# A change to a kernel

A Trainium2 kernel in raw Bass. Each change is traced through the code before it is run; then its result is given, and at the end why.

## The inputs

From the reference program:

~~~python
D_MODEL = 2048
BATCH = 1
SEQ = 256
DEPTH = 2
MIX_WIDTH = 2048
CONV_WIDTH = 1024
CONV_KERNEL = 31
MOBA_HEADS = 8
MOBA_HEAD_DIM = 128
MOBA_WIDTH = MOBA_HEADS * MOBA_HEAD_DIM
MOBA_BLOCK = 256
MOBA_TOPK = 3
MOBA_QCHUNK = 32
EVEN_IN = 3 * CONV_WIDTH + 4 * MOBA_WIDTH
DSA_HEADS = 16
DSA_HEAD_DIM = 128
DSA_WIDTH = DSA_HEADS * DSA_HEAD_DIM
Q_LORA = 512
KV_LORA = 256
IDX_HEADS = 16
IDX_DIM = 64
DSA_TOPK_MAX = 256
DSA_QCHUNK = 128
ODD_IN = Q_LORA + KV_LORA + IDX_DIM + IDX_HEADS + DSA_WIDTH
N_EVEN = (DEPTH + 1) // 2
N_ODD = DEPTH // 2
EPS = 1e-6
DEPTH_2 = 1
CHUNK = 64
GDN_HEAD_DIM = 128
GDN_WIDTH = D_MODEL // 2
GDN_HEADS = GDN_WIDTH // GDN_HEAD_DIM
SC_WIDTH = D_MODEL - GDN_WIDTH
GDN_CONV = 4
SC_CONV = 3
FFN_CONV = 3
N_MEM = 256
XATTN_HEADS = 4
XATTN_HEAD_DIM = D_MODEL // XATTN_HEADS
D_FF = ((8 * D_MODEL // 3 + 255) // 256) * 256
N_MIX_IN = 4 * GDN_WIDTH + 2 * GDN_HEADS + 3 * SC_WIDTH
_drawn_inputs = setup_inputs
def setup_inputs(seed=0):
    out = dict(first_inputs(seed))
    for name, value in second_inputs(seed + 1).items():
        if name != "x":
            out[name + "_2"] = value
    return out
def setup_inputs(seed=0):
    import zlib
    import numpy as np
    out = dict(_drawn_inputs(seed))
    spreads = {}
    factors = {'even_norm': 7.387,
     'even_b_glu': 8.0,
     'even_b_dw': 5.939,
     'even_conv_ln_g': 8.0,
     'even_conv_ln_b': 8.0,
     'even_b_pw': 6.928,
     'odd_norm': 4.069,
     'odd_q_norm': 5.566,
     'odd_kv_norm': 8.0,
     'odd_ik_ln_g': 5.506,
     'odd_ik_ln_b': 6.53,
     'mix_norm_2': 3.703,
     'gdn_out_norm_2': 34.821,
     'xattn_norm_2': 8.0,
     'mem_norm_2': 8.0,
     'ffn_norm_2': 21.149,
     'final_norm_2': 7.853}
    for name, (base, spread) in spreads.items():
        noise = np.random.default_rng([zlib.crc32(name.encode()), seed]).standard_normal(out[name].shape)
        drawn = base * np.exp(spread * noise) if base else spread * noise
        out[name] = jnp.asarray(drawn.astype(out[name].dtype))
    for name, factor in factors.items():
        out[name] = (out[name] * factor).astype(out[name].dtype)
    return out
~~~

## The kernel

This version passes the check below. Parts that the changes do not touch are left out, as marked.

~~~python
from contextlib import ExitStack, contextmanager
import numpy as np
import concourse.bass as bass
from concourse import mybir
F32 = mybir.dt.float32
F32R = mybir.dt.float32r
ACT = mybir.ActivationFunctionType
ALU = mybir.AluOpType
AX_X = mybir.AxisListType.X
P = 128
T = 256
TT = T // P
D = 2048
KT = D // P
EPS = 1e-6
NEG = -1.0e30
CW = 1024
CT = CW // P
TAPS = 31
HEADS = 8
MOBA_SCALE = DSA_SCALE = 128 ** -0.5
TAKEN = -3.0e38
DSA_HEADS = 16
Q_LORA, KV_LORA = 512, 256
QT, CKT = Q_LORA // P, KV_LORA // P
IDX_HEADS, IDX_DIM = 16, 64
DSA_TOPK = T // 4
GH = 8
CHUNK = 64
N_MEM = 256
XH = 4
X_SCALE = (D // XH) ** -0.5
XT = D // XH // P
D_FF = 5632
FT = D_FF // P
# ... lines 36 to 42 stand in the diff
RING = 2
LAG = 3
ACC = 2
STG = 4
PAD = 4
class Seg:
    def __init__(self, name, units, kt, staged=False, wide=False):
        self.name, self.units, self.kt, self.staged, self.wide = name, units, kt, staged, wide
        self.gated = name in ("e_gt", "e_gt1", "e_agate", "o_gate0", "o_gate1", "g_z")
        self.paired = staged or self.gated or name in ("e_k", "e_q", "o_iq", "o_q", "g_c", "x_q", "x_k")
        self.kq = kt // 4
        self.k0 = 8 if name in ("e_out", "g_out") else 0
        self.per_chunk = 2 if wide else max(2, 2 * KT // kt)
def segments():
    s = [Seg("e_gt", 4, 16), Seg("e_val", 4, 16, True), Seg("e_gt1", 4, 16), Seg("e_val1", 4, 16, True), Seg("e_k", 8, 16),
         Seg("e_q", 8, 16), Seg("e_v", 8, 16, wide=True), Seg("e_bgate", 8, 16),
         Seg("e_agate", 8, 16), Seg("e_pw", 8, 8, True), Seg("e_out", 16, 16, wide=True),
         Seg("o_small", 7, 16), Seg("o_gate0", 8, 16), Seg("o_iq", 8, 4),
         Seg("o_gate1", 8, 16), Seg("o_q", 16, 4), Seg("o_out", 16, 16, wide=True),
         Seg("g_qkv", 24, 16, True), Seg("g_ab", 1, 16), Seg("g_z", 8, 16),
         Seg("g_c", 8, 16), Seg("g_h", 8, 16, True), Seg("g_b", 8, 16, True),
         Seg("g_out", 16, 16, wide=True),
         Seg("x_k", 16, 16), Seg("x_v", 16, 16, wide=True), Seg("x_q", 16, 16), Seg("x_out", 16, 16, wide=True)]
    for p, (_, tiles) in enumerate(FFN_PARTS):
        s += [Seg(f"f_up{p}", 2 * tiles, 16, True), Seg(f"f_down{p}", 16, tiles, wide=True)]
    n = c = f = w = paired = gated = 0
    st = STG
    for g in s:
        g.n0, g.s0, g.c0, g.d0, g.f0, g.w0 = n, st, c, paired, f, w
        g.chunks = (g.units + g.per_chunk - 1) // g.per_chunk
        n += g.units
        c += g.chunks
        g.g0 = gated
        gated += g.units if g.gated else 0
        paired += g.units if g.paired else 0
        st += g.units if g.staged else 0
        f += 0 if g.wide else g.units
        w += g.units // 4 if g.wide else 0
    return {g.name: g for g in s}
class Chain:
    def __init__(self, eng, sem):
        self.eng, self.sem, self.n, self.reg = eng, sem, 0, None
    def count(self):
        return self.n if self.reg is None else self.n + self.reg
    def link(self, ins):
        self.n += 1
        ins.then_inc(self.sem, 1)
        self.eng.wait_ge(self.sem, self.count())
    @contextmanager
    def loop(self, first, end, step):
        n0 = self.n
        with self.eng.Fori(first, end) as i:
            self.reg = (i - first) * step if step else None
            yield i
        assert self.n - n0 == step, f"the loop's body has {self.n - n0} links, not {step}"
        self.reg = None
        self.n = n0 + step * (end - first)
def param_rows(a):
    def row(x):
        return x.rearrange("a (m p) -> (a m) p", p=P)
    tables = [[("even_norm", row(a["even_norm"])), ("b_glu", row(a["even_b_glu"])), ("b_dw", row(a["even_b_dw"])),
               ("cln_g", row(a["even_conv_ln_g"])), ("cln_b", row(a["even_conv_ln_b"])), ("b_pw", row(a["even_b_pw"])),
               ("odd_norm", row(a["odd_norm"])), ("q_norm", row(a["odd_q_norm"])), ("kv_norm", row(a["odd_kv_norm"])),
               ("mix_norm", row(a["mix_norm_2"])), ("x_norm", row(a["xattn_norm_2"])), ("gdn_out", a["gdn_out_norm_2"])],
              [("mem_norm", row(a["mem_norm_2"])), ("ffn_norm", row(a["ffn_norm_2"])),
               ("sc_conv", a["sc_conv_2"].rearrange("a j (m p) -> (a j m) p", p=P)),
               ("ik_g", a["odd_ik_ln_g"]), ("ik_b", a["odd_ik_ln_b"])],
# ... lines 110 to 168 left out
def build(nc, a, out):
    S = segments()
# ... lines 171 to 180 left out
    KB = 1024
# ... lines 182 to 211 left out
    SCR = at[0]
    at[0] += 8 * KB + 256
    AR = at[0]
# ... lines 215 to 227 left out
    pe_pt = place("pe_pt", [P, 2, TT, T], off=SCR + 4 * KB)
    p_third = place("p_third", [P, TT, T], off=XSQ)
    small = place("small", [P, 3, 8], off=SCR + 8 * KB)
    gate = place("gate", [P, DSA_HEADS, T], off=AR)
# ... lines 232 to 309 left out
    def p_slot(a_):
        return (a_ - A_ODD) % 3 if A_ODD <= a_ < A_X else a_ % 2
# ... lines 312 to 317 left out
    ps = [nc.alloc_psum_tensor(f"ps{i}", [P, 512], F32) for i in range(8)]
    acc = ps[0:ACC]
    names = ["params_loaded", "tables_loaded", "tables_turned", "x_loaded00", "x_loaded01", "x_loaded10", "x_loaded11", "gain_loaded", "first_loaded", "first_hi", "first_lo", "consts_ready", "rows_turned", "params_ready",
# ... lines 321 to 325 left out
             "o_ready", "o_drained", "out_scaled_dve", "out_scaled_act", "stored",
# ... lines 327 to 331 left out
    sem = {n: nc.alloc_semaphore(n) for n in names}
# ... lines 333 to 343 left out
    H_GROUPS = {"conv": 0, "qe": 2, "ya": 4, "cq": 6, "cq_again": 7, "gate": 8, "gdn": 12, "xattn": 16}
# ... lines 345 to 350 left out
    def gate_tile(k):
# ... lines 352 to 364 left out
    def gated_tile(g, jj):
        to, first = {"e_gt": (sig, 0), "e_gt1": (sig, 4), "e_bgate": (bg, 0), "e_agate": (ag, 0), "o_gate0": (gate, 0), "o_gate1": (gate, 8),
# ... lines 367 to 370 left out
    def chunk_src(g, c, k):
        cols2 = g.per_chunk * P
        w1, w2 = a["even_w_in"][0], a["w_mix_in_2"][0]
        start = {"e_gt": (w1, CW), "e_val": (w1, 0), "e_gt1": (w1, CW + 4 * P), "e_val1": (w1, 4 * P),
# ... lines 375 to 379 left out
                 "o_iq": (a["odd_w_iq"][0], 0), "o_q": (a["odd_w_qb"][0], 0), "o_out": (a["odd_w_out"][0], 0),
# ... lines 381 to 397 left out
    def wide_src(g, i, b):
        where = {"e_v": (a["even_w_in"][0], 5 * CW, 0), "e_out": (a["even_w_out"][0], 0, 0), "o_out": (a["odd_w_out"][0], 0, 0),
# ... lines 400 to 470 left out
    def _(pool):
# ... lines 472 to 499 left out
        pool.wait_ge(sem["o_drained"], A_ODD + DSA_HEADS)
# ... lines 501 to 522 left out
        pool.wait_ge(sem["h_ready"], H_GROUPS["gdn"] + 4)
# ... lines 524 to 544 left out
    def pair(g, c):
        if g.name == "o_out" and c == 0:
# ... lines 547 to 571 left out
    def _(pe):
# ... lines 573 to 625 left out
        def wide_unit(g, j, cat, tiles_ready, act0, parts=range(TT), tile=None):
            n, c, q = g.n0 + j, j // 4, j % 4
            slot, group = n % WHL, g.w0 + c
            pe.wait_ge(sem["lo_ready"], n + 1)
            for t in parts:
                o, toks = pair(g, c)[t], slice(t * P, (t + 1) * P)
                if q == 0 and group >= 2:
                    pe.wait_ge(sem["emptied"], 2 * (group - 2) + t + 1)
                for kk in range(g.kq):
                    step = q * g.kq + kk
                    k = (step + g.k0) % g.kt
                    if c == 0 and t == 0:
                        if tiles_ready is not None and step % 4 == 0:
                            pe.wait_ge(sem["h_ready"], tiles_ready + step // 4 + 1)
                        if act0 is not None and k % 2 == 0:
                            pe.wait_ge(sem["act_ready"], act0 + k // 2 + 1)
                    first, end = step == 0, step == g.kt - 1
                    hi, lo = quarter(whi[slot], g, kk), quarter(wlo[slot], g, kk)
                    rows_of = cat[:, k] if tile is None else tile(k)
                    mm(o[:], rows_of[:, 0, toks], hi, start=first, stop=False)
                    mm(o[:], rows_of[:, 0, toks], lo, start=False, stop=False)
                    ins = mm(o[:], rows_of[:, 1, toks], hi, start=False, stop=end)
                if q == 3 and t == 0:
                    ins.then_inc(sem["row_ready"], 1)
            if t == TT - 1:
                ins.then_inc(sem["acc_ready"], 1)
        def wide_seg(name, cat=None, tiles_ready=None, act0=None, first=0, norm=None, rows_apart=False, tile=None):
            g = S[name]
            if rows_apart:
                for j in range(first, g.units - 4):
                    wide_unit(g, j, h_cat if cat is None else cat, tiles_ready, act0, tile=tile)
                for t in range(TT):
                    for j in range(g.units - 4, g.units):
                        wide_unit(g, j, h_cat if cat is None else cat, tiles_ready, act0, (t,), tile=tile)
                return
            for j in range(first, g.units):
                wide_unit(g, j, h_cat if cat is None else cat, tiles_ready, act0, tile=tile)
# ... lines 663 to 730 left out
        def e_values(h, a_):
            o = ps[6 + a_ % 2]
            mm(o[:, 0:T], ve[:, 0, h * P:(h + 1) * P], pe_pt[:, a_ % 2, 0, :], start=True, stop=False)
            return mm(o[:, P:T], ve[:, 1, h * P:(h + 1) * P], pe_pt[:, a_ % 2, 1, 0:P], start=False, stop=True)
# ... lines 735 to 743 left out
        def e_heads_beside(u0):
            def also(j):
# ... lines 746 to 755 left out
                if 4 <= u_ < 4 + HEADS:
# ... lines 757 to 760 left out
                    e_values(h, h).then_inc(sem["o_ready"], 1)
# ... lines 762 to 765 left out
                if u_ == 12:
                    pe.wait_ge(sem["conv_total"], 2)
                    pe.wait_ge(sem["masked"], HEADS)
                    mm(ps[3][:, 0:T], ones[:], xsq[:], start=True, stop=True).then_inc(sem["conv_var"], 1)
            return also
        seg("e_bgate", also=e_heads_beside(0))
        seg("e_agate", also=e_heads_beside(8), read="agate_read")
        seg("e_pw", tiles_ready=H_GROUPS["conv"])
        wide_seg("e_out", tiles_ready=H_GROUPS["qe"], rows_apart=True)
        turn_first(1)
        seg("o_small", norm=1)
        def key_beside(j):
            if j == 0:
                pe.wait_ge(sem["cq_sq"], 1)
                for t in range(QT):
                    mm(ps[2][:, 0:T], ones[:], osq[:, t, :], start=(t == 0), stop=(t == QT - 1))
                for t in range(CKT):
                    mm(ps[3][:, 0:T], ones[:], osq[:, QT + t, :], start=(t == 0), stop=(t == CKT - 1))
                mm(ps[4][:, 0:T], ones[0:IDX_DIM, :], ik[0:IDX_DIM, :], start=True, stop=True).then_inc(sem["cq_stat"], 1)
            if j == 2:
                pe.wait_ge(sem["ik_sq"], 1)
                mm(ps[5][:, 0:T], ones[0:IDX_DIM, :], ikt[0:IDX_DIM, :], start=True, stop=True).then_inc(sem["ik_var"], 1)
            if j == 4:
                for kt in range(TT):
                    ins = nc.tensor.transpose(ps[7][:, T + kt * IDX_HEADS:T + (kt + 1) * IDX_HEADS],
                                              iw[IW, kt * P:(kt + 1) * P], ident[IW, IW])
                ins.then_inc(sem["iw_turned"], 1)
        def index_beside(j):
            if j == 0:
                pe.wait_ge(*emptied(S["o_iq"], 8))
                pe.wait_ge(sem["iw_ready"], 1)
                pe.wait_ge(sem["ik_copied"], 16)
            for p in ((0, 1), (2,), (3, 4), (5,), (6, 7), (), (), ())[j]:
                two = (2 * p, 2 * p + 1)
                if p >= 3:
                    pe.wait_ge(sem["relu_ready"], two[1] - 5)
                for qt in range(TT):
                    for h in two:
                        r = slice(IDX_DIM * (h % 2), IDX_DIM * (h % 2) + IDX_DIM)
                        keys, c = (qt + 1) * P, qt * P
                        ins = mm(ps[2 + h % 6][:, c:c + keys], iq[r, p, qt * P:(qt + 1) * P], ik[r, 0:keys],
                                 start=True, stop=True)
                        if qt == TT - 1:
                            ins.then_inc(sem["idx_ready"], 1)
        seg("o_gate0", also=key_beside)
        seg("o_iq", H_GROUPS["cq"], rhs=cq_cat)
        seg("o_gate1", also=index_beside, read="tiles_read")
        def uk_turn(h):
            pe.wait_ge(ukv_loaded[h % UKV], 32 * (h // UKV + 1))
            if h >= 1:
                pe.wait_ge(sem["ukt_ready"], h)
            for ct in range(CKT):
                cols = slice(ct * P, (ct + 1) * P)
                ins = nc.tensor.transpose(ps[5][:, cols], ukv[:, h % UKV, 0, cols], ident[:])
            ins.then_inc(sem["uk_turned"], 1)
        def values_keys(h):
            pe.wait_ge(sem["ukt_ready"], h + 1)
            if h >= 2:
                pe.wait_ge(sem["vk_drained"], h - 1)
            o = ps[6 + h % 2]
            for kt in range(TT):
                keys = slice(kt * P, (kt + 1) * P)
                for ct in range(CKT):
                    mm(o[:, keys], ckv[:, ct, keys], ukv[:, h % UKV, 1, ct * P:(ct + 1) * P],
                       start=(ct == 0), stop=(ct == CKT - 1))
            for ct in range(CKT):
                ins = mm(o[:, T:2 * T], ukt[:, h % 2, ct * P:(ct + 1) * P], ckv[:, ct, :],
# ... lines 833 to 845 stand in the diff
            pe.wait_ge(*emptied(S["o_q"], h + 1))
            pe.wait_ge(sem["vk_drained"], h + 1)
            pe.wait_ge(sem["masked"], a_ - 1)
            for qt in range(TT):
                ins = mm(ps[2 + a_ % 2][:, span(qt)], qo[:, h, qt * P:(qt + 1) * P], vk_tile(h)[:, 1, 0:(qt + 1) * P],
                         start=True, stop=True)
            ins.then_inc(sem["scores_ready"], 1)
        def dsa_turn(h):
            a_ = A_ODD + h
            pe.wait_ge(sem["p_ready"], a_ + 1)
            pe.wait_ge(sem["pt_ready"], a_)
            for kt in range(TT):
                for qt in range(kt, TT):
                    ins = nc.tensor.transpose(ps[4][:, (kt + qt) * P:(kt + qt + 1) * P],
                                              p_half(a_, qt)[:, kt * P:(kt + 1) * P], ident[:])
            ins.then_inc(sem["pt_turned"], 1)
        def dsa_values(h):
            a_ = A_ODD + h
            pe.wait_ge(sem["pt_ready"], a_ + 1)
            if h == 0:
                pe.wait_ge(*emptied(S["o_q"], 16))
            pe.wait_ge(sem["o_drained"], a_ - 1)
            o, v = O_BANKS[h % 2], vk_tile(h)[:, 0]
            mm(o[:, 0:T], v[:, 0:P], pe_pt[:, a_ % 2, 0, :], start=True, stop=False)
            mm(o[:, P:T], v[:, P:T], pe_pt[:, a_ % 2, 1, 0:P], start=False, stop=True).then_inc(sem["o_ready"], 1)
        for s in range(DSA_HEADS + 3):
            if s < DSA_HEADS:
                dsa_scores(s)
            if 2 <= s < DSA_HEADS + 2:
                dsa_turn(s - 2)
            if s >= 3:
                dsa_values(s - 3)
            if s + V_AHEAD < DSA_HEADS:
# ... lines 879 to 887 stand in the diff
        seg("g_qkv", norm=2)
        tr = nc.tensor.transpose
        rows_ = [slice(b * CHUNK, (b + 1) * CHUNK) for b in range(P // CHUNK)]
        first, second = rows_
        def four(o, lhs, rhs):
            for i in range(4):
                ins = mm(o[:, i * P:(i + 1) * P], lhs(i), rhs(i), start=True, stop=True)
            return ins
        def chunks4(o, lhs, rhs, half=0):
            for i in range(4):
                for r in rows_:
                    c = (4 * half + i) * CHUNK
                    ins = mm(o[r, c:c + CHUNK], lhs(i, r), rhs(i, r), start=True, stop=True)
            return ins
        def turn4(o, src):
            for i in range(4):
                ins = tr(o[:, i * P:(i + 1) * P], src(i), ident[:])
            return ins
        def tile(t, hh, name):
            return lambda i: gt[2 * t + hh][name][:, i, :]
        def small(t, hh, name):
            return lambda i, r: gt[2 * t + hh][name][r, i, :]
        def eye(i, r):
            return ident[r, r]
        def ab_turn():
            pe.wait_ge(*emptied(S["g_ab"], 1))
            for t in range(TT):
                ins = tr(ps[2][:, 2 * GH * t:2 * GH * (t + 1)], ab[0:2 * GH, t * P:(t + 1) * P], ident[0:2 * GH, 0:2 * GH])
            return ins
        def cumsum():
            pe.wait_ge(sem["masks_ready"], 1)
            after(pe, "log_decay")
            lg = sm["lg"]
            for t in range(TT):
                r = lg[:, t * GH:(t + 1) * GH]
                mm(ps[3][:, t * GH:(t + 1) * GH], mat["triu"][:], r, start=True, stop=True)
                ins = mm(ps[3][:, 16 + t * GH:16 + (t + 1) * GH], ones[:], r, start=True, stop=True)
            return ins
        def l2_sum(s):
            after(pe, "l2_square", s)
            return mm(ps[4][:], ones[:], l2[:].rearrange("p a t -> p (a t)"), start=True, stop=True)
        def log_rows(t, hh):
            after(pe, "l2_scale", 7)
            if t:
                after(pe, "attn", 0, 1)
                if hh:
                    pe.wait_ge(sem["posted"], S["g_b"].s0 + 8)
            one = lambda name: lambda i: sm[name][:, t * GH + 4 * hh + i:t * GH + 4 * hh + i + 1].to_broadcast([P, P])
            four(bank_x(t, hh), one("lg"), lambda i: mat["triu"][:])
            return four(bank_y(t, hh), one("beta"), lambda i: ident[:])
        def qk(which, t, hh):
            return lambda i: qkv[:, which * GH + 4 * hh + i, t * P:(t + 1) * P]
        def gram(t, hh):
            after(pe, "beta_decay" if t else "log_diff", t, hh)
            four(bank_x(t, hh), qk(1, t, hh), qk(1, t, hh))
            return four(query_bank(t, hh), qk(1, t, hh), qk(0, t, hh))
        def a_turn(t, hh):
            after(pe, "a_t", t, hh)
            return chunks4(bank_x(t, hh), lambda i, r: gt[2 * t + hh]["AT"][r, i, r], eye)
        def pow2(t, hh):
            after(pe, "attn" if t else "low", t, hh)
            chunks4(bank_y(t, hh), small(t, hh, "LT"), small(t, hh, "L"), 0)
            return chunks4(bank_y(t, hh), small(t, hh, "L"), small(t, hh, "LT"), 1)
        def pow4(t, hh):
            after(pe, "pow2_c", t, hh)
            after(pe, "aoff", t, hh)
# ... lines 954 to 1056 left out
        for name, key in steps.of("pe", 14):
            if (name, key) == ("o_turn", (1,)):
                after(pe, "o_gate", 0)
                wide_unit(S["g_out"], 0, h_cat, H_GROUPS["gdn"], None)
            go(name, *key)
        wide_seg("g_out", tiles_ready=H_GROUPS["gdn"], first=1, norm=4)
# ... lines 1063 to 1072 left out
        def x_values(h, a_):
            for d in range(XT):
                o = ps[6 + d // 2][:, (d % 2) * T:(d % 2 + 1) * T]
                c = (XT * h + d) * P
                for kt in range(TT):
                    ins = mm(o, xv[:, kt, c:c + P], pe_pt[:, a_ % 2, kt, :], start=(kt == 0), stop=(kt == 1))
# ... lines 1079 to 1097 left out
        def head_values(h):
# ... lines 1099 to 1101 left out
            x_values(h, a_).then_inc(sem["o_ready"], 1)
# ... lines 1103 to 1115 left out
        wide_unit(x_out, 0, h_cat, H_GROUPS["xattn"], None)
        head_scores(3)
        wide_unit(x_out, 1, h_cat, H_GROUPS["xattn"], None)
        head_turn(3)
        head_values(3)
        wide_seg("x_out", tiles_ready=H_GROUPS["xattn"], first=2, rows_apart=True)
# ... lines 1122 to 1126 left out
    def _(act):
# ... lines 1128 to 1206 left out
        def split_to(n1):
            for n in range(st["split"], n1):
                g, j = seg_of_unit[n]
                split(g, j, n)
            st["split"] = max(st["split"], n1)
        def drain_to(n1):
            for n in range(st["drained"], n1):
                drain(seg_of_unit[n][0], n)
            st["drained"] = max(st["drained"], n1)
# ... lines 1216 to 1219 left out
        def seg(name, late=None, unrolled=False, tail=None):
            g = S[name]
            straight = g.units % 4 != 0 or g.name == "o_small" or unrolled or g.per_chunk > 2 or g.gated
            for j in range(g.units if straight else 4):
                split_to(g.n0 + j + 1)
                drain_to(g.n0 + j + 1 - LAG)
# ... lines 1226 to 1239 left out
        def section(name, ahead=WHL):
            drain_to(S[name].n0)
# ... lines 1242 to 1265 left out
        def wide_seg(name, beside):
            g = S[name]
            for j in range(g.units):
                split_to(g.n0 + j + 1)
                drain_to(g.n0 + j + 1 - LAG)
# ... lines 1271 to 1298 left out
        def halved_norm(k, roots, halves, g, then):
            drain_to(S[then].n0)
# ... lines 1301 to 1360 left out
        def pt_step(a_, pt, src, used, h):
            act.wait_ge(sem["pt_turned"], a_ + 1)
            if h >= 2:
                act.wait_ge(used, h - 1)
            cols = 2 * T if a_ >= A_X else P + T
            af(flat(pt[:, a_ % 2])[:, 0:cols], src[:, 0:cols], ACT.Copy).then_inc(sem["pt_ready"], 1)
        def e_heads_beside(u0):
            def also(i, b):
                u_ = u0 + 4 * i + b
                if 6 <= u_ < 6 + HEADS:
                    h = u_ - 6
                    pt_step(h, pe_pt, ps[4 + h % 2], sem["o_ready"], h)
# ... lines 1373 to 1378 left out
                if u_ == 14:
                    act.wait_ge(sem["conv_centred"], 1)
                    act.wait_ge(sem["o_ready"], HEADS)
# ... lines 1382 to 1390 left out
        drain_to(agate.n0 + 6)
# ... lines 1392 to 1394 left out
        drain_to(agate.n0 + 7)
        functions_to("e_agate", 6)
        def conv_round(q):
            act.wait_ge(sem["agate_read"], q + 1)
            h_round(H_GROUPS["conv"] + q, 1, lambda _: conv[:, 4 * q:4 * q + 4],
                    lambda _: act.wait_ge(sem["conv_silu"], 4 * q + 4), 4 * q)
        def qe_round(q):
            if q == 0:
                act.wait_ge(sem["acc_ready"], agate.n0 + 8)
                act.wait_ge(sem["o_drained"], HEADS)
            h_round(H_GROUPS["qe"] + q, 1, lambda _: qe[:, 4 * q:4 * q + 4], lambda _: None, CT + 4 * q)
        def ya_round(q):
            if q == 0:
                act.wait_ge(sem["acc_ready"], pw.n0 + 8)
            h_round(H_GROUPS["ya"] + q, 1, lambda _: ya[:, 4 * q:4 * q + 4],
                    lambda _: act.wait_ge(sem["posted"], pw.s0 + 4 * q + 4), 4 * q)
        split_to(pw.n0 + 2)
        conv_round(0)
        split_to(pw.n0 + 3)
        conv_round(1)
        section("e_pw")
        functions_to("e_agate", 8)
        seg("e_pw", lambda i, b: qe_round(4 * i + b - 1) if 4 * i + b in (1, 2) else None)
        for j in range(3):
            split_to(e_out.n0 + j + 1)
            drain_to(pw.n0 + 6 + j)
        ya_round(0)
        ya_round(1)
        wide_seg("e_out", lambda c: squares(S["e_out"], c))
        halved_norm(1, 2, 1, S["e_out"], "o_small")
        seg("o_small")
        split_to(S["o_gate0"].n0 + 2)
        drain_to(S["o_gate0"].n0)
        af(osq[:, 0:QT], cq[:], ACT.Square)
        act.wait_ge(*emptied(S["o_small"], S["o_small"].units))
        af(osq[:, QT:QT + CKT], ckv[:], ACT.Square).then_inc(sem["cq_sq"], 1)
        def key_beside(i, b):
            if 4 * i + b == 2:
                act.wait_ge(sem["cq_stat"], 1)
                af(orq[:, 0, :], ps[2][:, 0:T], ACT.Sqrt, bias=eps[:], scale=1.0 / Q_LORA)
                af(orq[:, 1, :], ps[3][:, 0:T], ACT.Sqrt, bias=eps[:], scale=1.0 / KV_LORA).then_inc(sem["cq_std"], 1)
            if 4 * i + b == 4:
                act.wait_ge(sem["ik_var"], 1)
                af(rstd[IK], ps[5][IK, 0:T], ACT.Sqrt, bias=eps[IK], scale=1.0 / IDX_DIM).then_inc(sem["ik_std"], 1)
            if 4 * i + b == 5:
                act.wait_ge(sem["cq_normed"], 1)
                af(cq_hi[:], cq[:], ACT.Copy).then_inc(sem["hhi_ready"], 1)
        def relu_step(h):
            act.wait_ge(sem["idx_ready"], h + 1)
            if h >= 2:
                act.wait_ge(sem["idx_added"], h - 1)
            af(relu[:, h % 2], ps[2 + h % 6][:, 0:P + T], ACT.Relu).then_inc(sem["relu_ready"], 1)
        def index_beside(i, b):
            j = 4 * i + b
            for h in INDEX_AT[j]:
                relu_step(h)
        seg("o_gate0", key_beside)
        seg("o_iq", tail="o_gate0")
        seg("o_gate1", index_beside)
        split_to(S["o_q"].n0 + 2)
        drain_to(S["o_q"].n0 - 2)
        split_to(S["o_q"].n0 + 3)
        act.wait_ge(sem["tiles_read"], 1)
        h_round(H_GROUPS["cq_again"], 1, lambda q: cq[:], lambda q: None)
        drain_to(S["o_q"].n0)
        functions_to("o_gate1", 6)
        def vk_copy(h):
            act.wait_ge(sem["vk_ready"], h + 1)
            if h >= VKS:
                act.wait_ge(sem["o_ready"], A_ODD + h - VKS + 1)
            af(flat(vk_tile(h)), ps[6 + h % 2][:], ACT.Copy).then_inc(sem["vk_drained"], 1)
        def ukt_copy(h):
            act.wait_ge(sem["uk_turned"], h + 1)
            if h >= 2:
                act.wait_ge(sem["vk_ready"], h - 1)
# ... lines 1470 to 1481 stand in the diff
        def gate_round(q):
            act.wait_ge(sem["o_drained"], A_ODD + 4 * q + 4)
            if q == 1:
                act.wait_ge(sem["vk_ready"], DSA_HEADS)
            if q % 2 == 0:
                act.wait_ge(sem["scores_ready"], A_ODD + 4 * q + 8)
# ... lines 1488 to 1497 stand in the diff
                ukt_copy(s + V_AHEAD + 1)
            if s in (1, 3, 5, 7):
# ... lines 1500 to 1509 stand in the diff
            gained_squares(c)
        wide_seg("o_out", mix_squares)
        drain_to(S["g_qkv"].n0)
        table_for_roots()
        square_row(S["o_out"], 0)
        act.wait_ge(sem["gained"], 7)
        square(x[:, 0, 3 * WIDE:], 1, 0, 3)
        root_of(0, "half_totalled", 2, "half_std")
        root_of(0, "half_totalled", 3, "half_std", 1)
        split_to(S["g_qkv"].n0 + 3)
        square_row(S["o_out"], 1)
        act.wait_ge(sem["gained"], 8)
        square(last_row, 1, 1, 3)
        root_of(1, "totalled", 3, "std_ready")
        root_of(1, "totalled", 4, "std_ready", 1)
        halved_rows(2, 4, S["o_out"], [row_of(x, c) for c in range(3)] + [last_row])
        def silu_behind(i, b):
            if b == 3 and not (isinstance(i, int) and i == 0):
                late_silu(i - 1)
        seg("g_qkv", silu_behind)
        ach = Chain(act, sem["act_chain"])
        t3 = lambda name, n=TT: sm[name][:].rearrange("p (t h) -> p t h", t=n)
        flat4 = lambda t: t[:].rearrange("p a t -> p (a t)")
        def ab_exp():
            act.wait_ge(sem["gdn_loaded"], 32)
            after(act, "ab_copy")
            af(t3("beta"), t3("abt")[:, :, 0:GH], ACT.Sigmoid)
            ach.link(af(sm["sp"][:], sm["at"][:], ACT.Abs))
            ach.link(af(sm["sp"][:], sm["sp"][:], ACT.Exp, scale=-1.0))
            af(sm["alog"][:], sm["alog"][:], ACT.Exp)
            return af(sm["sp"][:], sm["sp"][:], ACT.Ln, bias=1.0)
        def cum_exp():
            after(act, "cumsum")
            af(sm["gcum"][:], ps[3][:, 0:16], ACT.Copy)
            return af(sm["eg"][:], ps[3][:, 0:16], ACT.Exp)
        def to_last_exp():
            after(act, "to_last")
            return af(sm["dl"][:], sm["dl"][:], ACT.Exp)
        def l2_square(s):
            if s >= 1:
                after(act, "l2_scale", s - 1)
            else:
                act.wait_ge(sem["qkv_silu"], 6)
                after(act, "ab_turn")
            return af(l2[:], qkv[:, 2 * s:2 * s + 2, :], ACT.Square)
        def l2_root(s):
            after(act, "l2_sum", s)
            return af(l2[:].rearrange("p a t -> p (a t)"), ps[4][:], ACT.Sqrt, bias=eps[:])
        def decay_q(t, hh):
            after(act, "log_rows", t, hh)
            return af(flat4(gt[2 * t + hh]["eg"]), bank_x(t, hh)[:], ACT.Exp)
        def decay(t, hh):
            after(act, "log_diff", t, hh)
            return af(gt[2 * t + hh]["dT"][:], gt[2 * t + hh]["dT"][:], ACT.Exp)
        def copier(step, bank_, name):
            def go(t, hh):
                after(act, step, t, hh)
                return af(flat4(gt[2 * t + hh][name]), bank_(t, hh)[:], ACT.Copy)
            return go
        def small_copier(step, name):
            def go(t, hh):
                after(act, step, t, hh)
                return af(flat4(gt[2 * t + hh][name]), bank_x(t, hh)[:, 0:4 * CHUNK], ACT.Copy)
            return go
        heads = lambda v: v.rearrange("p (h c) -> p h c", h=4)
        rows_ = [slice(b * CHUNK, (b + 1) * CHUNK) for b in range(P // CHUNK)]
# ... lines 1576 to 1634 left out
        drain_to(S["g_b"].n0 + 8)
# ... lines 1636 to 1675 left out
        for j in range(x_v.units):
            split_to(x_v.n0 + j + 1)
            drain_to(x_v.n0 + j + 1 - LAG)
# ... lines 1679 to 1690 left out
        def heads_beside(v):
            for h in range(XH - 1):
                if v == XT * h + 8:
                    exp_step(A_X + h)
                if v == XT * h + 9:
                    pt_step(A_X + h, pe_pt, ps[4 + h % 2], sem["o_ready"], A_X + h)
        for j in range(16):
            split_to(S["x_q"].n0 + j + 1)
            drain_to(S["x_q"].n0 + j + 1 - LAG)
# ... lines 1700 to 1707 left out
        for q in range(3):
            split_to(S["x_out"].n0 + q + 1)
            drain_to(S["x_q"].n0 + 14 + q)
# ... lines 1711 to 1717 left out
        pt_step(A_X + 3, pe_pt, ps[5], sem["o_ready"], A_X + 3)
# ... lines 1719 to 1721 left out
        for p in range(3):
# ... lines 1723 to 1734 left out
            for j in range(down.units):
                split_to(down.n0 + j + 1)
                drain_to(down.n0 + j + 1 - LAG)
# ... lines 1738 to 1756 left out
    def _(dve):
# ... lines 1758 to 1831 left out
        def split_to(n1):
            for n in range(st["split"], n1):
                g, j = seg_of_unit[n]
                split(g, j, n)
            st["split"] = max(st["split"], n1)
# ... lines 1837 to 2013 left out
        def mask_step(a_, bias, scale, bank_=None):
            dve.wait_ge(sem["scores_ready"], a_ + 1)
            if a_ >= 2:
                dve.wait_ge(sem["pt_turned"], a_ - 2 if A_ODD <= a_ < A_X else a_ - 1)
# ... lines 2018 to 2036 left out
        def e_heads_beside(u0):
            taps = conv_taps(220, 7)
            def also(i, b):
# ... lines 2040 to 2048 left out
                if 7 <= u_ < 7 + HEADS:
                    h = u_ - 7
                    dve.wait_ge(sem["o_ready"], h + 1)
# ... lines 2052 to 2074 left out
        h_rest(H_GROUPS["conv"], 0, conv[:, 0:4])
        split_to(pw.n0 + 3)
        h_rest(H_GROUPS["conv"], 1, conv[:, 4:8])
        section("e_pw")
        seg("e_pw", lambda i, b: h_rest(H_GROUPS["qe"], 4 * i + b - 1, qe[:, 16 * i + 4 * b - 4:16 * i + 4 * b], CT)
# ... lines 2080 to 2083 left out
        for q in range(2):
            h_rest(H_GROUPS["ya"], q, ya[:, 4 * q:4 * q + 4])
# ... lines 2086 to 2088 left out
        def key_beside(i, b):
# ... lines 2090 to 2112 left out
            if 4 * i + b == 6:
                dve.wait_ge(sem["hhi_ready"], H_GROUPS["cq"] + 1)
# ... lines 2115 to 2118 left out
                    .then_inc(sem["iw_ready"], 1)
        def index_add(h):
            dve.wait_ge(sem["relu_ready"], h + 1)
            if h:
                dve.wait_ge(sem["idx_added"], h)
            for qt in range(TT):
                w = iwt[:, qt, h:h + 1]
                total_, score = isum[:, span(qt)], relu[:, h % 2, span(qt)]
                if h == 0:
                    ins = nc.vector.tensor_scalar(total_, score, w, None, ALU.mult)
                else:
                    ins = stt(total_, score, w, total_, ALU.mult, ALU.add)
            ins.then_inc(sem["idx_added"], 1)
        def index_beside(i, b):
            j = 4 * i + b
            for h in INDEX_AT[j]:
                index_add(h)
            if j == 7:
                dve.wait_ge(sem["idx_added"], IDX_HEADS)
                ch.link(tt(iwork[:], isum[:], causal[:], ALU.add))
                top_k(3)
        rounds = [0]
        def top_k(n1):
            for r in range(rounds[0], n1):
                qt = r % 2
                ch.link(nc.vector.max(top8[:, qt, :], iwork[:, span(qt)]))
                ch.link(nc.vector.match_replace(out=iwork[:, span(qt)], in_to_replace=top8[:, qt, :],
                                                in_values=iwork[:, span(qt)], imm_value=TAKEN))
            rounds[0] = max(rounds[0], n1)
        seg("o_gate0", key_beside, unrolled=True)
        seg("o_iq")
        seg("o_gate1", index_beside, unrolled=True, sums_first=True)
        split_to(S["o_q"].n0 + 2)
        post_to(S["o_q"].n0 - 2)
        top_k(5)
        post_to(S["o_q"].n0 - 1)
        split_to(S["o_q"].n0 + 3)
        dve.wait_ge(sem["hhi_ready"], H_GROUPS["cq_again"] + 1)
        tt(h_lo[:, 0:QT], cq[:], h_hi[:, 0:QT].bitcast(F32), ALU.subtract).then_inc(sem["h_ready"], 1)
        post_to(S["o_q"].n0)
        def choose(i, b):
            j = 4 * i + b
            if 3 <= j < 14:
                top_k(min(j + 3, 2 * DSA_TOPK // 8))
            if j == 14:
                ch.link(nc.vector.tensor_scalar(iwork[:], iwork[:], 0.5 * TAKEN, NEG, ALU.is_gt, ALU.mult))
                tt(dbias[:], iwork[:], causal[:], ALU.add).then_inc(sem["top_ready"], 1)
        seg("o_q", choose, unrolled=True)
        post_to(S["o_out"].n0)
        def gate_rest(q):
            dve.wait_ge(sem["hhi_ready"], H_GROUPS["gate"] + q + 1)
            cat, first = gate_group(q)
            hi_, lo_ = cat[:, first:first + 4, 0], cat[:, first:first + 4, 1]
            tt(lo_, gate[:, 4 * q:4 * q + 4], hi_.bitcast(F32), ALU.subtract).then_inc(sem["h_ready"], 1)
        dve.wait_ge(sem["top_ready"], 1)
        dve.wait_ge(sem["gated"], S["o_gate1"].g0 + 8)
        for s in range(DSA_HEADS + 3):
            if s < DSA_HEADS:
                mask_step(A_ODD + s, dbias, DSA_SCALE)
            if 1 <= s <= DSA_HEADS:
                scale_step(A_ODD + s - 1)
            if s >= 3:
                h = s - 3
                dve.wait_ge(sem["o_ready"], A_ODD + h + 1)
                tt(gate[:, h, :], gate[:, h, :], O_BANKS[h % 2][:, 0:T], ALU.mult).then_inc(sem["o_drained"], 1)
            if s in (2, 4, 6, 8):
# ... lines 2185 to 2194 stand in the diff
            add(S["o_out"], c)
            gain(gain1, c, SQUARES[1] + 4 * c, 0)
        wide_seg("o_out", o_step, rows_apart=True)
        post_to(S["g_qkv"].n0)
        def two_norms(t, squared, totalled, std, rstd, count):
            one, root1 = tok_rstd1[:, t:t + 1], root[:, 1, t:t + 1]
            total_of(t, squared).then_inc(sem[totalled], 1)
            ch.link(total_of(t, squared, 1))
            inverse_of(t, std, count, tok_rstd1).then_inc(sem[rstd], 1)
            dve.wait_ge(sem[rstd], count)
            ch.link(tt(root1, root1, one, ALU.mult))
            tt(root1, root1, one, ALU.mult).then_inc(sem[totalled], 1)
            ch.link(inverse_of(t, std, count + 1, tok_rstd, 1))
            tt(tok_rstd[:, t:t + 1], tok_rstd[:, t:t + 1], one, ALU.mult).then_inc(sem[rstd], 1)
            dve.wait_ge(sem[rstd], count + 1)
        last = x[:, 1, 3 * WIDE:]
        add_row(S["o_out"], 0)
        dve.wait_ge(sem["squared"], SQUARES[2] - 3)
        tt(x[:, 0, 3 * WIDE:], x[:, 0, 3 * WIDE:], gain1[:, 3 * WIDE:], ALU.mult).then_inc(sem["gained"], 1)
        two_norms(0, SQUARES[2] - 2, "half_totalled", "half_std", "half_rstd", 2)
        scaled(2, x, 0)
        scaled(2, x, 1)
        split_to(S["g_qkv"].n0 + 2)
        add_row(S["o_out"], 1)
        dve.wait_ge(sem["emptied"], 2 * S["o_out"].w0 + 8)
        two = lambda v: v.rearrange("p (a t) -> p a t", a=2)
        tt(last_row, two(last), two(gain1[:, 3 * WIDE:]), ALU.mult).then_inc(sem["gained"], 1)
        two_norms(1, SQUARES[2], "totalled", "std_ready", "rstd_ready", 3)
        one_scaled(2, x)
        ch.link(tt(last, last, gain1[:, 3 * WIDE:], ALU.mult))
        turned_rows(2, x)
        seg("g_qkv", links=12)
        t3 = lambda name, n=TT: sm[name][:].rearrange("p (t h) -> p t h", t=n)
        all4 = lambda m: m[:].unsqueeze(1).to_broadcast([P, 4, P])
        b4 = lambda bank_: bank_[:].rearrange("p (h c) -> p h c", h=4)
        s4 = lambda bank_: bank_[:, 0:4 * CHUNK].rearrange("p (h c) -> p h c", h=4)
        all4c = lambda m: m[:].unsqueeze(1).to_broadcast([P, 4, CHUNK])
        rows_ = [slice(b * CHUNK, (b + 1) * CHUNK) for b in range(P // CHUNK)]
        def ab_copy():
            after(dve, "ab_turn")
            dve.wait_ge(sem["gdn_loaded"], 32)
            ch.link(nc.vector.tensor_copy(sm["abt"][:], ps[2][:, 0:32]))
            return tt(t3("at"), t3("abt")[:, :, GH:2 * GH], sm["dtb"][:].unsqueeze(1).to_broadcast([P, TT, GH]), ALU.add)
        def log_decay():
            after(dve, "ab_exp")
            ch.link(stt(sm["lg"][:], sm["at"][:], 0.0, sm["sp"][:], ALU.max, ALU.add))
            return stt(t3("lg"), t3("lg"), -1.0, sm["alog"][:].unsqueeze(1).to_broadcast([P, TT, GH]), ALU.mult, ALU.mult)
        def to_last():
            after(dve, "cum_exp")
            return tt(sm["dl"][:], ps[3][:, 16:32], sm["gcum"][:], ALU.subtract)
        def factors():
            after(dve, "to_last_exp")
            return tt(sm["bg"][:], sm["beta"][:], sm["eg"][:], ALU.mult)
        def l2_scale(s):
            after(dve, "l2_root", s)
            r = l2[:]
            ch.link(nc.vector.reciprocal(r, r))
            v = qkv[:, 2 * s:2 * s + 2, :]
            return stt(v, v, (P ** -0.5) if s < 4 else 1.0, r, ALU.mult, ALU.mult)
        def log_diff(t, hh):
            if t:
                after(dve, "decay_q", t, hh)
            else:
                after(dve, "log_rows", t, hh)
            dve.wait_ge(sem["masks_ready"], 1)
            for i in range(4):
# ... lines 2261 to 2375 left out
        def ysc_rest(q):
            dve.wait_ge(sem["hhi_ready"], H_GROUPS["gdn"] + q + 1)
# ... lines 2378 to 2391 left out
        for q in range(2):
            dve.wait_ge(sem["hhi_ready"], H_GROUPS["gdn"] + q + 3)
# ... lines 2394 to 2427 left out
        def x_drain(h):
            dve.wait_ge(sem["o_ready"], A_X + h + 1)
# ... lines 2430 to 2444 left out
        def o_rest(q):
            h_rest(H_GROUPS["xattn"], q, xk[:, 4 * q:4 * q + 4])
# ... lines 2447 to 2516 left out
~~~

## The check

Each version is built for the chip and then run in the instruction-level simulator with its race detector on. The run must end, and the outputs must be finite and agree with the reference within bounds. A version can fail by a data race, a semaphore race, a deadlock, NaN or inf, wrong values, a read of memory that it has not written, or a refusal by the build. The simulator fills memory that was never written with NaN and refuses most reads of bytes that still belong to an earlier tile. The race detector takes semaphore waits and drains, with what follows from them, as order. Queue order serves between TensorE's matmuls and transposes, except in the row-tile case below; on another engine it does not order a compute instruction's write after an earlier compute instruction's read, whatever the distance. It also counts as data races, when nothing orders them, two engines on one PSUM bank and 32-partition quadrant, reads included; two matmuls from different row tiles of one tiling mode into one bank and quadrant; and two Pool instructions in which different Q7 cores both read or both write the same 16 partitions, the cores being counted from each operand's start partition. A wait on an engine's compute instruction covers its earlier compute instructions. Most reads of SBUF or PSUM bytes last written under another tensor's name are refused, padding included.

## Change 1, to the kernel above

~~~diff
--- before.py
+++ after.py
@@ -36,7 +36,7 @@
 A_ODD, A_X = HEADS, HEADS + DSA_HEADS
 FFN_PARTS = [(0, 16), (16, 16), (32, 12)]
 WIDE = 4 * P
-V_AHEAD = 7
+V_AHEAD = 6
 INDEX_AT = ((), (), (0, 1, 2), (3, 4, 5), (6, 7, 8), (9, 10, 11), (12, 13, 14, 15), ())
 NORMS = ("even_norm", "odd_norm", "mix_norm", "x_norm", "mem_norm", "ffn_norm")
 WHL = 4
@@ -833,13 +833,13 @@
                          start=(ct == 0), stop=(ct == CKT - 1))
             ins.then_inc(sem["vk_ready"], 1)
         def values_beside(j):
-            if j == 1:
+            if j == 3:
                 pe.wait_ge(sem["ckv_normed"], 1)
                 pe.wait_ge(sem["idx_added"], IDX_HEADS)
                 uk_turn(0)
-            if j >= 2 and j % 2 == 0:
-                values_keys(j // 2 - 1)
-                uk_turn(j // 2)
+            if j >= 4 and j % 2 == 0:
+                values_keys(j // 2 - 2)
+                uk_turn(j // 2 - 1)
         seg("o_q", H_GROUPS["cq_again"], rhs=h_cat, also=values_beside)
         def dsa_scores(h):
             a_ = A_ODD + h
@@ -879,9 +879,9 @@
                 values_keys(s + V_AHEAD)
             if s + V_AHEAD + 1 < DSA_HEADS:
                 uk_turn(s + V_AHEAD + 1)
-            if s in (10, 14, 18):
+            if s in (11, 16, 18):
                 pe.wait_ge(sem["vk_drained"], DSA_HEADS)
-                wide_unit(S["o_out"], (s - 10) // 4, None, H_GROUPS["gate"], None, tile=gate_tile)
+                wide_unit(S["o_out"], {11: 0, 16: 1, 18: 2}[s], None, H_GROUPS["gate"], None, tile=gate_tile)
         pe.wait_ge(sem["masked"], A_ODD + DSA_HEADS)
         wide_seg("o_out", tiles_ready=H_GROUPS["gate"], first=3, tile=gate_tile, rows_apart=True)
         turn_first(2)
@@ -1470,12 +1470,13 @@
             af(ukt[:, h % 2, :], ps[5][:, 0:KV_LORA], ACT.Copy).then_inc(sem["ukt_ready"], 1)
         def values_beside(i, b):
             j = 4 * i + b
-            if j == 4:
+            if j == 6:
                 ukt_copy(0)
-            if j >= 5 and j % 2:
-                vk_copy((j - 5) // 2)
-                ukt_copy((j - 5) // 2 + 1)
+            if j >= 7 and j % 2:
+                vk_copy((j - 7) // 2)
+                ukt_copy((j - 7) // 2 + 1)
         seg("o_q", values_beside, tail="o_gate1", unrolled=True)
+        drain_to(S["o_out"].n0 - 2)
         vk_copy(V_AHEAD - 1)
         ukt_copy(V_AHEAD)
         drain_to(S["o_out"].n0)
@@ -1488,10 +1489,10 @@
             cat, first = gate_group(q)
             af(cat[:, first:first + 4, 0], gate[:, 4 * q:4 * q + 4], ACT.Copy).then_inc(sem["hhi_ready"], 1)
         for s in range(DSA_HEADS + 2):
+            if s >= 2:
+                pt_step(A_ODD + s - 2, pe_pt, ps[4], sem["o_ready"], A_ODD + s - 2)
             if s < DSA_HEADS:
                 exp_step(A_ODD + s)
-            if s >= 2:
-                pt_step(A_ODD + s - 2, pe_pt, ps[4], sem["o_ready"], A_ODD + s - 2)
             if s + V_AHEAD < DSA_HEADS:
                 vk_copy(s + V_AHEAD)
             if s + V_AHEAD + 1 < DSA_HEADS:
@@ -1500,10 +1501,8 @@
                 split_to(S["o_out"].n0 + (s + 1) // 2)
             if s in (8, 12, 16):
                 gate_round((s - 8) // 4)
-            if s == 12:
+            if s == 13:
                 split_to(S["o_out"].n0 + 5)
-            if s == 16:
-                split_to(S["o_out"].n0 + 6)
         gate_round(3)
         def mix_squares(c):
             squares(S["o_out"], c)
@@ -2185,10 +2184,8 @@
                 split_to(S["o_out"].n0 + s // 2)
             if s in (9, 13, 17):
                 gate_rest((s - 9) // 4)
-            if s == 13:
+            if s == 14:
                 split_to(S["o_out"].n0 + 5)
-            if s == 17:
-                split_to(S["o_out"].n0 + 6)
         gate_rest(3)
         dve.wait_ge(sem["gain1_loaded"], 16)
         def o_step(c):
~~~

### Trace

1. Hunks in order.
 - `V_AHEAD` 7 → 6.
 - PE `values_beside`: the first `uk_turn` moves from j=1 to j=3 and the heads shift by one (banks 5, 6, 7; `uk_turned`, `vk_ready`).
 - PE head loop: wide units at s = 11, 16, 18, formerly 10, 14, 18.
 - ACT `values_beside`: shifted by two units, plus `drain_to(S["o_out"].n0 - 2)` before `vk_copy(V_AHEAD - 1)`.
 - ACT head loop: `pt_step(s-2)` goes before `exp_step(s)`.
 - ACT splits: unit 4 moves from s=12 to 13, and the unit 5 split at s=16 is removed.
 - DVE splits: unit 4 moves from s=13 to 14, and the unit 5 split at s=17 is removed.

2. Head coverage on PE. At j=3 comes `uk_turn(0)`. At j=4, `values_keys(0)` and `uk_turn(1)`; at j=8, `values_keys(2)` and `uk_turn(3)`; at j=14, `values_keys(5)` and `uk_turn(6)`. The loop then gives `values_keys(s + 6)` = 6 at s=0 up to 15 at s=9, and `uk_turn(s + 7)` = 7 up to 15 at s=8. Every head appears once.

3. Head coverage on ACT. At j=6 comes `ukt_copy(0)`. At j=7, 9, ..., 15 come `vk_copy(0..4)` and `ukt_copy(1..5)`. After the segment come `vk_copy(5)` and `ukt_copy(6)`; the loop gives `vk_copy(6..15)` and `ukt_copy(7..15)`. All 16 increments of `vk_drained` and `ukt_ready` remain, so the counts stay aligned with h.

4. Can PE and ACT block each other inside `o_q`? PE at j=4 needs `ukt_ready` 1, which ACT posts at j=6. By then ACT has run `split_to(n0+7)` and `drain_to(n0+4)`, so the newest drained unit is 3, finished before PE's j=4 step. Unit 6's split reuses the slot of unit 2 with four slots, also finished. At the end, PE j=14 needs `ukt_ready` 6, posted by ACT at j=15, where the drain reaches unit 12 and the split slot is that of unit 11. The old code had the same distances (PE 2 against ACT 4, PE 14 against ACT 15), and the trips above close it on their own.

5. The added drain asks for unit 13 of `o_q`. PE completes unit 13 before `values_keys(5)` at j=14, and that step needs only `ukt_ready` 6 and `vk_drained` 4 (`vk_copy(3)`, ACT j=13). Nothing PE needs to finish unit 13 lies behind the new line. It also empties the accumulator before ACT turns to `vk_copy(5)`, whose producer precedes unit 15.

6. Does moving PE's waits for `ckv_normed` and `idx_added` from j=1 to j=3 uncover an access? The index scores use `ps[2 + h % 6]`, banks 2 to 7. `uk_turn(0)` is the first new writer of bank 5 and still follows both waits. `values_keys` comes after it. `acc = ps[0:ACC]` is banks 0 and 1, so units 1 to 3 touch no index bank.

7. Loop entry. PE s=0 runs `values_keys(6)`: it needs `ukt_ready` 7, from `ukt_copy(6)` before the loop, and `vk_drained` 5. `uk_turn(7)` needs `ukt_ready` 7. For s=5: `values_keys(11)` needs `ukt_ready` 12, from `ukt_copy(11)` at ACT s=4, and `vk_drained` 10, from `vk_copy(9)` at s=3. At s=9, `values_keys(15)` needs `ukt_copy(15)` at ACT s=8. No wait points forward.

8. Reordered ACT steps: can `pt_step(s-2)` wait on something that needs `exp_step(s)`? It waits for `pt_turned` of head s-2. PE issues that in iteration s after `dsa_scores(s)`, which waits `masked >= a_ - 1`, masks through s-2. The turn needs `p_ready` of s-2, from DVE `scale_step` in iteration s-1, after `mask_step(s-1)` and after `exp_step(s-2)`. DVE's mask of s-1 needs turns only through head s-4. None needs exp of s. The other wait, `o_ready >= A_ODD+s-3`, is values of head s-4, PE iteration s-1. The cycle does not exist at s=2, 9 or 15; at s=16 and 17 only `pt_step` runs.

9. Memory of the reorder. `pt_step` writes `pe_pt[:, a_ % 2]` and reads bank 4. The slot's previous reader is values of a_-2, covered by `used, h - 1`. PE rewrites bank 4 only after `pe.wait_ge(sem["pt_ready"], a_)`. The first such write at s=2 follows `masked` for heads 0 and 1 through the two earlier exps, and DVE's `top_ready` wait before all masks, so earlier scratch work by DVE is ordered. `exp_step` keeps its own mask chain; it only issues later.

10. `vk_tile` reuse. `vk_copy(s+6)` waits `o_ready` at `A_ODD + h - VKS + 1`; the wait follows h. One head less ahead makes it ask for an older head at each s, so it relaxes. The definition of VKS is left out.

11. Wide units. s=11 → unit 0, needing `h_ready` 9; the DVE `gate_rest(0)` is at s=9. s=16 → unit 1, needing 10, from DVE s=13. s=18 → unit 2, needing 11: ACT `gate_round(2)` at s=16 waits `scores_ready` 24 and `o_drained` 20, both reached, and DVE s=17 completes it. Units stay in order 0, 1, 2, so `start` and the accumulation are intact. `vk_drained` 16 comes from ACT s=9 and protects the bank pair before unit 0.

12. Split of unit 4. It reuses the slot of unit 0 (`n % WHL`, WHL = 4). ACT s=13 must follow PE s=11's unit; that unit needs only ACT s=9 and DVE s=9 events. PE iteration 11 before it needs masks through 9 and `p_ready` of 9. DVE s=14 follows ACT s=13. No cycle.

13. Removal of unit 5's early split. `split_to` is cumulative from `st["split"]`, so unit 5 is split by `wide_seg` at j=5 on both engines. Both engines have split through unit 4 at entry. PE's unit 3 needs `h_ready` 12 from `gate_round(3)` and `gate_rest(3)`, issued before the wide segment, so unit 1, 2 and 3 complete regardless of unit 5. Could ring-slot release matter? Unit 5's split frees a weight chunk later, and DVE waits `gain1_loaded` before `wide_seg`. The queue that issues that load is left out, so its place relative to weight chunks cannot be read; nothing printed puts it behind one.

14. The loads of `ukv` and their gating are also left out. `uk_turn` keeps its `ukv_loaded` wait with a count by h, so no early read is possible. A stall would need an unseen queue coupling.

15. Weighing. Every changed wait is met by an event issued earlier, each head and unit is handled once, and no guard was removed. The riskiest new access is ACT's earlier write of `pe_pt` ahead of exp, closed by `act.wait_ge(used, h - 1)` and the `pt_turned` wait. What remains is the hidden load-queue order. The forecast is a pass.

Verdict before the run: it passes the check (chance of passing: 83 in 100).

### Result

The version passed the check. It also gave the right result on a Trainium2 chip.

## Why change 1 passed

A near version deadlocked:

~~~text
DeadlockException: Deadlock detected!
simulate(): machine quiescent with 44 timeline(s) still parked — deadlock:
  core 0 I-13745: parked on SemWait { wait: SyncWait { sync_type: semaphore, id: 159, ant_name: Some("pt_turned"), wait_mode: sem_ge_imm, wait_value: Some(24), wait_reg: None }, receive_overhead_ns: 4 }
  core 0 I-16968: parked on SemWait { wait: SyncWait { sync_type: semaphore, id: 161, ant_name: Some("o_ready"), wait_mode: sem_ge_imm, wait_value: Some(23), wait_reg: None }, receive_overhead_ns: 7 }
[cut]
~~~

From that version to this one:

~~~diff
--- before.py
+++ after.py
@@ -882,5 +882,5 @@
             if s in (11, 16, 18):
                 pe.wait_ge(sem["vk_drained"], DSA_HEADS)
-                wide_unit(S["o_out"], (s - 10) // 3, None, H_GROUPS["gate"], None, tile=gate_tile)
+                wide_unit(S["o_out"], {11: 0, 16: 1, 18: 2}[s], None, H_GROUPS["gate"], None, tile=gate_tile)
         pe.wait_ge(sem["masked"], A_ODD + DSA_HEADS)
         wide_seg("o_out", tiles_ready=H_GROUPS["gate"], first=3, tile=gate_tile, rows_apart=True)
~~~

The easiest place to break was the map from loop trip to unit of `o_out`. In `wide_unit`, unit j starts at step 4j and waits for `h_ready` at `H_GROUPS["gate"] + j + 1`: 9, 10 and 11 for units 0, 1 and 2. DVE posts these in `gate_rest(0)`, `gate_rest(1)` and `gate_rest(2)`, at s = 9, 13 and 17.

`{11: 0, 16: 1, 18: 2}[s]` keeps each unit behind its post. Unit 2 comes at s=18, after PE's s=17 has issued `dsa_turn(15)` and `dsa_values(14)`.

The near version's `(s - 10) // 3` gives 0, 2, 2. Unit 2 then stands at s=16 and unit 1 is never computed. PE waits for `h_ready` 11, which DVE posts only in s=17, behind its wait for `o_ready` 8 + 14 + 1 = 23. PE would post that in its own s=17. This is the second parked wait, I-16968. ACT in s=17 runs `pt_step` for head 15 and waits for `pt_turned` 24, also PE's s=17: I-13745. PE's own parked wait is cut from the message, so `h_ready` 11 is the likely one.

The deciding rule comes from the code: a wait on an in-order queue must not need a post that depends on a later instruction of that queue.

The trace in hindsight. The forecast was right. Step 11 decided it: it evaluated the map at 11, 16 and 18 and matched `h_ready` 9, 10, 11 with DVE s=9, 13, 17; the recount agrees. Step 8's `pt_step` order also recounts correctly. 

Step 4's "with four slots" for the narrow units is a guess, since their code is left out. Step 9 leans on `exp_step`, step 10 on `VKS`, step 12 on the unprinted wait inside `split`, and steps 13 and 14 on unprinted load queues. The pass settles the doubts about the load queues for this version. Step 15 named `pe_pt` as the riskiest access, while the near version broke at the unit map of step 11.

To carry over. When matmul units are moved among the trips of a head loop, evaluate the unit index at every listed trip, and check that each unit's operand wait is posted without needing a later trip of the same queue.
